# A change to a kernel

A Trainium2 kernel in raw Bass. Each change is traced through the code before it is run; then its result is given, and at the end why.

## The inputs

From the reference program:

~~~python
D_MODEL = 1024
BATCH = 1
SEQ = 2048
DEPTH = 1
D_MIX = D_MODEL
HEAD_DIM = 64
W_A = D_MIX // 4
W_B = D_MIX // 4
W_C = D_MIX - W_A - W_B
N_HEADS_A = W_A // HEAD_DIM
N_Q_HEADS = W_C // HEAD_DIM
GQA_GROUP = 4
N_KV_HEADS = N_Q_HEADS // GQA_GROUP
KV_W = N_KV_HEADS * HEAD_DIM
CHUNK = 128
CONV_WIDTH = 31
CONV_PAD = CONV_WIDTH // 2
WINDOW = 128
BLOCK = 128
N_BUCKETS = 32
MAX_DISTANCE = 128
LN_EPS = 1e-5
NEG_INF = -1e30
DEEPNORM_ALPHA = (2 * DEPTH) ** 0.25
DEEPNORM_BETA = (8 * DEPTH) ** -0.25
SPLITS = (W_A, W_A, W_A,
          W_B, W_B, W_B,
          W_C, KV_W, KV_W, W_C)
D_IN = 3 * W_A + 3 * W_B + 2 * W_C + 2 * KV_W
ATTN_WIDTH = 3 * D_MODEL // 4
N_ATTN_HEADS = ATTN_WIDTH // HEAD_DIM
CONV_WIDTH_2 = D_MODEL - ATTN_WIDTH
MIX_WIDTH = ATTN_WIDTH + CONV_WIDTH_2
IN_WIDTH = 4 * ATTN_WIDTH + 4 * CONV_WIDTH_2
CONV_K = 3
DILATED_PATTERNS = ((128, 1), (512, 4), (2048, 16))
ROPE_THETA = 10000.0
NORM_EPS = 1e-6
_drawn_inputs = setup_inputs
def setup_inputs(seed=0):
    out = dict(first_inputs(seed))
    for name, value in second_inputs(seed + 1).items():
        if name != "x":
            out[name + "_2"] = value
    return out
def setup_inputs(seed=0):
    import zlib
    import numpy as np
    out = dict(_drawn_inputs(seed))
    spreads = {}
    factors = {'gmlp_ln_g': 7.308,
     'gmlp_ln_b': 8.0,
     'b_spatial': 3.601,
     'conv_b': 8.0,
     'conv_ln_g': 6.17,
     'conv_ln_b': 8.0,
     'attn_sink': 64.0,
     'rel_bias': 3.238,
     'norm_pre_g_2': 3.735,
     'norm_post_g_2': 46.444}
    for name, (base, spread) in spreads.items():
        noise = np.random.default_rng([zlib.crc32(name.encode()), seed]).standard_normal(out[name].shape)
        drawn = base * np.exp(spread * noise) if base else spread * noise
        out[name] = __import__('jax').numpy.asarray(drawn.astype(out[name].dtype))
    for name, factor in factors.items():
        out[name] = (out[name] * factor).astype(out[name].dtype)
    return out
~~~

## The kernel

This version passes the check below. Parts that the changes do not touch are left out, as marked.

~~~python
import itertools
import concourse.bass as bass
from concourse import mybir
F32 = mybir.dt.float32
FR = mybir.dt.float32r
FH = mybir.dt.float16
BF = mybir.dt.bfloat16
ALU = mybir.AluOpType
ACT = mybir.ActivationFunctionType
S, D = 2048, 1024
NT = S // 128
NEG = -1e30
LN_EPS = 1e-5
# ... lines 14 to 19 stand in the diff
class Sem:
    def __init__(self, h):
        self.h, self.n, self.base = h, 0, 0
    def up(self, by=1):
        self.n += by
        return self.h, by
    def at(self, k):
        return self, (self.base + k if k > 0 else 0)
    def now(self):
        return self, self.n
# ... lines 30 to 32 left out
    def wait_ge(self, sem, value):
        if self.seen.get(sem, 0) < value:
            self.seen[sem] = value
            self.e.wait_ge(sem.h, value)
def two_block_program(nc, A, out, ctx, stack):
    pe, act, dve, pool, sp = (Engine(e) for e in (nc.tensor, nc.scalar, nc.vector, nc.gpsimd, nc.sync))
# ... lines 39 to 42 left out
    def sem(name):
        if name not in named:
            kind = kind_of(name)
            old = spare.get(kind)
            named[name] = old.pop() if old else Sem(ctx.enter_context(nc.semaphore(f"{name}_{next(serial)}")))
            named[name].base = named[name].n
        return named[name]
    def sems(name, n):
        return [sem(f"{name}{i}") for i in range(n)]
# ... lines 52 to 66 left out
    def scratch(name, shape, dt=F32):
        return nc.dram_tensor("scr_" + name, shape, dt, kind="Internal").ap()
    def f(ap):
        return ap.bitcast(F32)
    def sb(name, shape, dt=F32, scope=ctx):
        return scope.enter_context(nc.sbuf_tensor(name, shape, dt))
    def sbs(name, n, shape, dt=F32, scope=ctx):
        return [sb(f"{name}{i}", shape, dt, scope) for i in range(n)]
    banks = [ctx.enter_context(nc.psum_tensor(f"bank{i}", [128, 512], F32)) for i in range(8)]
    bank_free = [(sem("p_mm"), 0)] * 8
    class Banks:
        def __init__(self, ids):
            self.ids, self.n = ids, 0
        def take(self, freed):
            b = self.ids[self.n % len(self.ids)]
            self.n += 1
            before, bank_free[b] = bank_free[b], freed
            return banks[b], before
    ident = sb("ident", [128, 128])
    sink = sb("sink", [128, 8])
    gT = sb("gT", [128, 8])
    bT = sb("bT", [128, 8])
    g2T = sb("g2T", [128, 8])
# ... lines 90 to 92 left out
    cw2 = sb("cw2", [128, 2, 3])
# ... lines 94 to 97 left out
    FIRST, REST = (c_first, 48), (c_rest, 128)
    POWER = (g_set, 1)
    def sp_first_constants():
        for dst, src in ((ident[:], A["c_ident"]), (gT[:], A["ln_in_g"].rearrange("(t p) -> p t", p=128)),
                         (bT[:], A["ln_in_b"].rearrange("(t p) -> p t", p=128))):
            nc.sync.dma_start(dst, src, allow_slow_non_contiguous=True).then_inc(*c_first.up(16))
    def sp_other_constants():
        pairs = [(sink[:], A["attn_sink"].partition_broadcast(128).rearrange("p a h -> p (a h)")),
                 (g2T[:], A["norm_pre_g_2"].rearrange("(t p) -> p t", p=128)),
                 (bs[:], A["b_spatial"][0].rearrange("h i -> i h")),
                 (cb[:], A["conv_b"][0].rearrange("(c p) -> p c", p=128))]
# ... lines 109 to 111 left out
        for dst, src in pairs:
# ... lines 113 to 115 left out
        ins = None
# ... lines 117 to 186 left out
    def norm_stage(tag, scope, src, gain, shift, gain_ready, x_ready, late, xh, xl, keep, wts, outs, heads, ones):
# ... lines 188 to 199 left out
        vr = sbs(f"{tag}vr", 2, [128, 512], F32, scope)
# ... lines 201 to 205 left out
        work = [("load", 0)]
# ... lines 207 to 219 left out
        for item in work:
# ... lines 221 to 235 left out
        def sp_fetch(g):
            for t in range(4):
# ... lines 238 to 245 stand in the diff
                dve.wait_ge(*x_in[t].at(16 * (g + 1)))
# ... lines 247 to 250 left out
                dve.wait_ge(*d_st.now())
# ... lines 252 to 413 left out
        d_z, d_cg, d_tap, d_si, d_ug, d_row = sem("d_z"), sem("d_cg"), sem("d_tap"), sem("d_si"), sem("d_ug"), sem("d_row")
        fbuf, tbuf = sbs("s1s", 3, [128, 512], F32, scope), sbs("s1st", 2, [128, 512], F32, scope)
        ain, acc = sb("ain", [128, S + 30], scope=scope), sb("acc", [128, S], scope=scope)
# ... lines 417 to 419 left out
        work, taps, n_bias, n_conv, n_ug = [], [], 0, -1, -1
# ... lines 421 to 444 left out
        for at, item in enumerate(work):
# ... lines 446 to 616 left out
        d_si, d_st, d_nm, d_ws, d_vl, d_sp, d_cb = (sem("d_" + n) for n in ("si", "st", "nm", "ws", "vl", "sp", "cb"))
# ... lines 618 to 624 left out
        rows = {n: sb("row" + n, [128, 256], scope=scope) for n in ("ag", "ab", "cg", "cb")}
        work, open_ = [], [["ws", 0, 0]]
# ... lines 627 to 656 left out
        for at, item in enumerate(work):
# ... lines 658 to 750 left out
                    nc.vector.scalar_tensor_tensor(fbuf[i % 2][:], tbuf[t][:], 1.0, plan["bank", 1, i][0][:], ALU.add, ALU.mult).then_inc(*d_si.up())
# ... lines 752 to 867 left out
        kT = [sb(f"kT{n}", [128, S], FR, scope) for n in ("A", "B", "l")]
# ... lines 869 to 872 left out
        sm, pr = sbs("sm", 3, [128, 384], F32, scope), sbs("pr", 5, [128, 384], F32, scope)
        pth, ptl = sbs("pth", 4, [128, 384], FH, scope), sbs("ptl", 4, [128, 384], FH, scope)
        mx = sbs("mx", 3, [128, 5, 8], F32, scope)
        wo = OutWeights("wo", scope, A["w_out"][0], 128, 1, wo_hi, wo_lo)
        q_in, g_in, k_in, b_in, v_in = sems("q", 2), sems("cg", 3), sems("k1", 4), sems("b1", 4), sems("v1", 4)
        p_s, p_pt, p_o = sem("p_s"), sem("p_pt"), sem("p_o")
        a_ph, a_ex, a_sk = sem("a_ph"), sem("a_ex"), sem("a_sk")
        d_mx, d_pl, d_nm, d_y, d_ns = sem("d_mx"), sem("d_pl"), sem("d_nm"), sem("d_y"), sem("d_ns")
        g_y, g_w = sem("g_y"), sem("g_w")
        wo.split_by(g_w, 2)
        N = 8 * NT
        units = []
        sbk, tbk, obk = Banks([0, 1, 2, 3]), Banks([4, 5]), Banks([6, 7])
# ... lines 886 to 1052 left out
    def project_stage(scope, Y, wo):
# ... lines 1054 to 1057 left out
        xr = sbs("xr", 5, [128, D], F32, scope)
        st, mv, rs = sb("stP", [128, 5, 12], scope=scope), sb("mvP", [128, 5, 2], scope=scope), sb("rsP", [128, 5], scope=scope)
        y_in, x_in, x_out, c_in, x_last = sems("yin", 3), sems("xr", 5), sems("xo", 5), sem("ld0"), sem("x1last")
        p_tr, p_mm = sem("p_tr"), sem("p_mm")
        a_yh = sem("a_yh")
        d_yl, d_rs, d_z, d_st, d_fn = sem("d_yl"), sem("d_rs"), sem("d_z"), sem("d_st"), sem("d_fn")
        g_bc, g_rs, g_pw, g_fn = sem("g_bc"), sem("g_rs"), sem("g_pw"), sem("g_fn")
        tbk, mbk = Banks([0, 1, 2, 3]), Banks([4, 5, 6, 7])
        t_bank, m_bank = {}, {}
        for n in range(NT):
# ... lines 1068 to 1073 stand in the diff
                pe.wait_ge(*before)
                pe.wait_ge(*y_in[n % 3].at(16 * (n // 3 + 1)))
                for c in range(4):
                    src = yin[n % 3][:, 128 * c:128 * c + 128] if h == 0 else Y[:, n, 128 * c:128 * c + 128]
                    ins = nc.tensor.transpose(bank[:, 128 * c:128 * c + 128], src, ident[:])
                ins.then_inc(*p_tr.up())
        def pe_program():
            pe_turn(0)
            for n in range(NT):
# ... lines 1083 to 1086 left out
                for h in range(2):
# ... lines 1088 to 1091 left out
                    products(bank[:], lambda c: (yh[:, c, :], yl[:, c, :]), lambda c: (wo.hi[:, c, cs], wo.lo[:, c, cs]), 8).then_inc(*p_mm.up())
        def act_program():
            for n in range(NT):
                for h in range(2):
                    act.wait_ge(*p_tr.at(2 * n + h + 1))
# ... lines 1097 to 1103 stand in the diff
        def dve_turn(n):
# ... lines 1105 to 1170 left out
        def sp_program():
# ... lines 1172 to 1175 left out
            sp_fetch(2)
# ... lines 1177 to 1183 stand in the diff
        pool_program()
# ... lines 1185 to 1191 stand in the diff
        p_mm, a_q, a_qh, d_rp, d_ql = sem("p_mm"), sem("a_q"), sem("a_qh"), sem("d_rp"), sem("d_ql")
        hbuf, lbuf = sbs("s2sh", 2, [128, 512], FR, scope), sbs("s2sl", 2, [128, 512], FR, scope)
        cosT, sinT = sb("cosT", [128, S], scope=scope), sb("sinT", [128, S], scope=scope)
        qf, qr = sbs("qf", 3, [128, 512], F32, scope), sbs("qr", 2, [128, 512], F32, scope)
        bk, tiles = Banks(range(8)), []
        for n in range(6):
            dst, r0, scale = ((q2h, q2l), 256 * n, -0.125) if n < 3 else ((k2h, k2l), 256 * (n - 3), 1.0)
# ... lines 1199 to 1203 left out
        N = len(tiles)
# ... lines 1205 to 1220 left out
        def act_split(m):
            act.wait_ge(*d_rp.at(3 * m + 3))
            act.wait_ge(*h_out[m % 2].at(16 * (m // 2)))
            act.wait_ge(*d_ql.at(m - 1))
            nc.scalar.activation(hbuf[m % 2][:], qf[m % 3][:], ACT.Copy).then_inc(*a_qh.up())
# ... lines 1226 to 1242 stand in the diff
        def sp_store(m):
            x = tiles[m]
            dh, dl = (d[x["r"]:x["r"] + 128, x["c"]:x["c"] + 512] for d in x["dst"])
            sp.wait_ge(*a_qh.at(m + 1))
            nc.sync.dma_start(dh, f(hbuf[m % 2][:])).then_inc(*h_out[m % 2].up(16))
# ... lines 1248 to 1268 left out
    def gate_stage(scope, wts, first, xh, xl):
        begin()
        s_out, h_out, l_out = sems("sf", 3), sems("sh", 2), sems("sl", 2)
        p_mm = sem("p_mm")
        a_hc, a_t, a_bh = sem("a_hc"), sem("a_t"), sem("a_bh")
# ... lines 1274 to 1280 stand in the diff
        for n, (what, c) in enumerate(kinds):
# ... lines 1282 to 1295 left out
        def pe_program():
            for x in tiles:
# ... lines 1298 to 1300 left out
                pe_dense(x["kind"], x["step"], x["g"], first + x["n"], wts, xh, xl, bank).then_inc(*p_mm.up())
        def act_program():
# ... lines 1303 to 1312 stand in the diff
                    nc.scalar.activation(tbuf[x["t"]][:], bank[:], ACT.Tanh, scale=0.5).then_inc(*a_t.up())
                    if what == "bt":
# ... lines 1315 to 1317 left out
                        nc.scalar.activation(hbuf[(k - 1) % 2][:], tbuf[x["t"]][:], ACT.Copy).then_inc(*a_bh.up())
        def dve_program():
            for x in tiles:
                bank, what, k, c = x["bank"][0], x["what"], x["k"], x["c"]
# ... lines 1322 to 1341 stand in the diff
                    nc.vector.tensor_tensor(acc[:, s:s + 512], bank[:], acc[:, s:s + 512], ALU.mult).then_inc(*d_bg.up())
                elif what == "bt":
                    tb, hb, lb = tbuf[x["t"]], hbuf[(k - 1) % 2], lbuf[(k - 1) % 2]
                    dve.wait_ge(*a_t.at(x["tk"]))
                    nc.vector.scalar_tensor_tensor(tb[:], tb[:], 1.0, bank[:], ALU.add, ALU.mult).then_inc(*d_bs.up())
# ... lines 1347 to 1378 left out
        pe_program()
# ... lines 1380 to 1402 stand in the diff
            nb = NT // d
            for g in range(16):
# ... lines 1405 to 1410 stand in the diff
            t = len(mixes)
            mixes.append(dict(j=j, q=quarter, final=final, by=by, t=t))
            mixing.append([t, [None] * delay + ["A"] + [None] * (3 if j < 5 else 0) + list("BCDEFG")])
        def mix_on(most, list_):
            for entry in mixing[:most]:
                part_ = entry[1].pop(0)
                if part_:
                    list_.append(("mix", entry[0], part_))
                if part_ == "G":
                    mixed[mixes[entry[0]]["j"], mixes[entry[0]]["q"]] = entry[0]
                if not entry[1]:
                    mixing.remove(entry)
        pair_parts, loading = [], []
        work += [("pair", 0, 4, k) for k in range(10)] + [("values", 0)] + [("pair", 0, 4, k) for k in range(10, 40)]
        def step(s):
# ... lines 1426 to 1431 left out
            if 0 <= s - 4 < N:
                work.append(("rest", s - 4))
            if 0 <= s - 6 < N:
# ... lines 1435 to 1457 stand in the diff
        def fetch_on(s_):
            while (5, s_ // 4) not in mixed:
                mix_on(2, later)
# ... lines 1461 to 1464 left out
        for n in range(NT):
# ... lines 1466 to 1469 left out
            if n + 2 < NT:
                fetch_on(n + 2)
            later.append(("project", n))
# ... lines 1473 to 1479 stand in the diff
        OPS = {"B": 3, "D": 5, "F": 4, "G": 6}
# ... lines 1481 to 1491 stand in the diff
                x = units[item[1]]
                if x["g"] % 2 == 0:
                    on_act = x["d"] < 16 and x["g"] % 4 == 2
                    n_row[not on_act] += 1
                    o_bank = obk.take(a_row.at(n_row[0]) if on_act else d_row.at(n_row[1]))
# ... lines 1497 to 1503 stand in the diff
                if part_ == "A":
                    m["slot"], m["k"] = len(mix_order) % 2, len(mix_order)
# ... lines 1506 to 1509 left out
                if part_ in OPS:
                    mix_n[m["by"]] += OPS[part_]
                    after[item[1], part_] = (g_mix if m["by"] == "pool" else d_mix).at(mix_n[m["by"]])
                if part_ == "G":
# ... lines 1514 to 1530 stand in the diff
            src = [kept[m["j"] % 2][:, 4 * m["q"]:4 * m["q"] + 4, :], c[:, :, 0, :], c[:, :, 1, :]]
            heads = [x[:, :, 0:130].rearrange("p t (h c) -> p t h c", h=2) for x in src]
            return src, heads, ce[k][:, 3], [ce[k][:, n] for n in range(3)], cd[k]
        def mix_ops(eng, e, m, part_, done):
# ... lines 1535 to 1554 left out
            elif part_ == "G":
# ... lines 1556 to 1562 left out
                e.tensor_tensor(V[0], V[0], V[2], ALU.add).then_inc(*done.up())
                gv = gt[m["slot"]][:].rearrange("p t (h c) -> p t h c", h=2)
                eng.wait_ge(*done.now())
                eng.wait_ge(*g_in[m["slot"]].at(16 * (m["k"] // 2 + 1)))
                e.tensor_tensor(gv, V[0], gv, ALU.mult).then_inc(*done.up())
# ... lines 1568 to 1591 stand in the diff
                bank, before = x["t"]
                pe.wait_ge(*before)
                pe.wait_ge(*a_ex.at(2 * u + 2))
                for hh in range(2):
                    for c in range(x["nk"]):
                        ins = nc.tensor.transpose(bank[:, w * hh + 128 * c:w * hh + 128 * c + 128], p[:, hh, 128 * c:128 * c + 128], ident[:])
# ... lines 1598 to 1617 left out
        def act_unit(item):
# ... lines 1619 to 1636 left out
            elif item[0] == "mix" and item[2] == "C":
                m = mixes[item[1]]
                act.wait_ge(*after[item[1], "B"])
                nc.scalar.activation(ce[m["slot"]][:, 0:3], ce[m["slot"]][:, 0:3], ACT.Exp).then_inc(*a_mix.up())
        def dve_unit(item):
            if item[0] == "scores":
                u, x = item[1], units[item[1]]
                w, row = x["w"], row_of(x)
# ... lines 1645 to 1653 stand in the diff
                w = 2 * x["w"]
                dve.wait_ge(*a_ph.at(u + 1))
                nc.vector.scalar_tensor_tensor(ptl[u % 3][:, 0:w], x["t"][0][:, 0:w], PSCALE, pth[u % 3][:, 0:w], ALU.mult, ALU.subtract).then_inc(*d_pl.up())
# ... lines 1657 to 1662 left out
            elif item[0] == "mix":
                m, part_ = mixes[item[1]], item[2]
                src, _, M, _, _ = mix_views(m)
                if part_ == "B":
# ... lines 1667 to 1673 left out
                    dve.wait_ge(*d_min.now())
                    nc.vector.tensor_tensor(M, M, src[2][:, :, 130:132], ALU.min).then_inc(*d_min.up())
                elif part_ == "E":
                    dve.wait_ge(*after[item[1], "D"])
                    nc.vector.reciprocal(M, M).then_inc(*d_rec.up())
# ... lines 1679 to 1685 stand in the diff
                    if item[2] == "G":
                        pool.wait_ge(*after[item[1], "G"])
                        nc.gpsimd.dma_start(mix_dst(m), gt[m["slot"]][:]).then_inc(*yp[m["slot"]].up(16))
        def sp_unit(item):
            if item[0] == "pair":
                _, j, parts, k = item
                c, hh, part_ = k // 10, k % 10 // 5, k % 5
                cols = slice(S // parts * c, S // parts * c + S // parts)
                done = q0_in[c] if parts > 1 else qk_in[j % 2]
                rows, own, buf = slice(128 * j + 64 * hh, 128 * j + 64 * hh + 64), slice(64 * hh, 64 * hh + 64), qk[j % 2]
                half = slice(64 * (part_ // 2), 64 * (part_ // 2) + 64)
# ... lines 1697 to 1703 stand in the diff
                    nc.sync.dma_start(f(buf[2 + hh][half, cols]), k2h[rows, cols]).then_inc(*done.up(16))
# ... lines 1705 to 1742 stand in the diff
            elif item[0] == "mix" and item[2] == "G" and mixes[item[1]]["by"] == "dve":
# ... lines 1744 to 1755 stand in the diff
        wait_all(hand_over([g_mix, *yp, *cm_in, *g_in]))
        scope.__exit__(None, None, None)
        with stack() as sc:
# ... lines 1759 to 1762 left out
            xr, ybuf = sbs("x2r", 3, [128, D], F32, sc), sbs("yo", 3, [128, D], F32, sc)
# ... lines 1764 to 1852 left out
            def sp_out(item):
                if item[0] == "fetch":
# ... lines 1855 to 1861 left out
                    for dst, src in zip(yt[n % 3], (c2h, c2l)):
                        nc.sync.dma_start(f(dst[:, 6:8, :]), src[:, rows].rearrange("(c p) s -> p c s", p=128)).then_inc(*t_in[n % 3].up(16))
                    sp.wait_ge(*g_y2.at(n - 2))
                    nc.sync.dma_start(xr[n % 3][:], x1[rows, :]).then_inc(*x_in[n % 3].up(16))
                elif item[0] == "split" and item[1] + 2 < wp.n:
                    wp.sp_load(item[1] + 2)
# ... lines 1868 to 1874 stand in the diff
                sp_out(item)
# ... lines 1876 to 1895 left out
    x1 = scratch("x1", [S, D])
    toep, biasd = scratch("toep", [8, 512]), scratch("biasd", [128, 8, 384])
    q2h, q2l = scratch("q2h", [768, S]), scratch("q2l", [768, S])
    k2h, k2l = scratch("k2h", [768, S]), scratch("k2l", [768, S])
# ... lines 1900 to 1906 stand in the diff
    AU, AV, AG, BA, BB, BG, CQ, CK, CV, CG = 0, 256, 512, 768, 1024, 1280, 1536, 2048, 2176, 2304
# ... lines 1908 to 1918 left out
    def queries(p0):
        def dst(i):
            r, c = 128 * (p0 + i // 4), 512 * (i % 4)
            return qh[r:r + 128, c:c + 512], ql[r:r + 128, c:c + 512]
        return dst
    with stack() as sc:
# ... lines 1925 to 1931 stand in the diff
            wait_all(hand_over())
        with stack() as s2:
            spatial_stage(s2, wts, 9, xh, xl)
            wait_all(hand_over())
    with stack() as s1:
        Y = sb("Y", [128, NT, 512], scope=s1)
        wo_hi, wo_lo = (sb("wo" + n, [128, 8, D], FR, s1) for n in "hl")
        with stack() as sc:
# ... lines 1940 to 1946 stand in the diff
    chunks2 += [chunk("f", [(H2, 128), (C2, 128)]), chunk("f", [(B2, 128), (GC2, 128)]), chunk("n", [(G2, 256)]),
                chunk("f", [(H2 + 128, 128), (C2 + 128, 128)]), chunk("f", [(B2 + 128, 128), (GC2 + 128, 128)]),
                chunk("n", [(G2 + 256, 256)]), chunk("n", [(G2 + 512, 256)])]
    def values(c):
        return lambda i: v23[256 * i:256 * i + 256, 4 * VW * c:4 * VW * c + 4 * VW].rearrange("(u p) c -> p u c", p=128)
    with stack() as sc:
# ... lines 1953 to 1959 stand in the diff
            wait_all(hand_over())
        with stack() as s2:
# ... lines 1962 to 2002 left out
~~~

## The check

Each version is built for the chip and then run in the instruction-level simulator with its race detector on. The run must end, and the outputs must be finite and agree with the reference within bounds. A version can fail by a data race, a semaphore race, a deadlock, NaN or inf, wrong values, a read of memory that it has not written, or a refusal by the build. The simulator fills memory that was never written with NaN and refuses most reads of bytes that still belong to an earlier tile.

## Change 1, to the kernel above

~~~diff
--- before.py
+++ after.py
@@ -14,6 +14,7 @@
 RMS_EPS = 1e-6
 DEEPNORM = 2 ** 0.25
 PATTERNS = (1, 4, 16)
+STRIPES = {1: 16, 4: 4, 16: 1}
 PSCALE = 1024.0
 VW = 194
 PW = 132
@@ -238,8 +239,9 @@
                 r = (4 * g + t) * 128
                 if g > 0:
                     sp.wait_ge(*p_tr.at(8 * g))
-                elif x_ready is not None:
-                    sp.wait_ge(*x_ready[t])
+                elif t == 0:
+                    for token in x_ready:
+                        sp.wait_ge(*token)
                 nc.sync.dma_start(xs[t][:], src[r:r + 128, :]).then_inc(*x_in[t].up(16))
         def dve_scale(g):
             for t in range(4):
@@ -1068,6 +1070,8 @@
             for h in range(2):
                 t_bank[n, h] = tbk.take(d_yl.at(2 * n + h + 1))
                 m_bank[n, h] = mbk.take(d_z.at(2 * n + h + 1))
+        def x1_rows(n):
+            return x1.rearrange("(r t l) c -> t l r c", r=16, t=NT)[n]
         def pe_turn(n):
             for h in range(2):
                 bank, before = t_bank[n, h]
@@ -1097,7 +1101,7 @@
                     act.wait_ge(*p_mm.at(2 * (n - 2)))
                     nc.scalar.activation(yt[n % 3][0][:, 4 * h:4 * h + 4, :], t_bank[n, h][0][:].rearrange("p (k s) -> p k s", k=4), ACT.Copy).then_inc(*a_yh.up())
             act.wait_ge(*d_fn.at(NT + 2))
-            nc.scalar.dma_start(x1[128 * (NT - 1):S, :], xr[(NT - 1) % 5][:]).then_inc(*x_last.up(16))
+            nc.scalar.dma_start(x1_rows(NT - 1), xr[(NT - 1) % 5][:]).then_inc(*x_last.up(16))
         def dve_residual(n):
             dve.wait_ge(*x_in[n % 5].at(16 * (n // 5 + 1)))
             nc.vector.tensor_scalar(xr[n % 5][:], xr[n % 5][:], mu_in[:, n:n + 1], rs_in[:, n:n + 1], ALU.subtract, ALU.mult).then_inc(*d_rs.up())
@@ -1177,7 +1181,7 @@
             for n in range(NT):
                 if n > 0:
                     sp.wait_ge(*g_fn.at(2 * n))
-                    nc.sync.dma_start(x1[128 * (n - 1):128 * n, :], xr[(n - 1) % 5][:]).then_inc(*x_out[(n - 1) % 5].up(16))
+                    nc.sync.dma_start(x1_rows(n - 1), xr[(n - 1) % 5][:]).then_inc(*x_out[(n - 1) % 5].up(16))
                 if n + 3 < NT:
                     sp_fetch(n + 3)
         sp_program()
@@ -1185,7 +1189,7 @@
         dve_program()
         act_program()
         pe_program()
-        return [(x_out[t], x_out[t].base + 16) for t in range(4)]
+        return [s.now() for s in (*x_out, x_last)]
     def rope_stage(scope, wts, first, xh, xl):
         begin()
         h_out, l_out, r_in, c_in = sems("sh", 2), sems("sl", 2), sems("qr", 2), sem("ld0")
@@ -1226,17 +1230,18 @@
         def dve_program():
             for m in range(N):
                 x = tiles[m]
-                c, q, r = x["c"], qf[m % 3], qr[m % 2]
+                q, r = (b[:].rearrange("p (r l) -> p r l", r=4) for b in (qf[m % 3], qr[m % 2]))
+                cos, sin = (b[:].rearrange("p (l r) -> p r l", r=16)[:, 4 * x["g"]:4 * x["g"] + 4, :] for b in (cosT, sinT))
                 dve.wait_ge(*a_q.at(m + 1))
                 dve.wait_ge(*r_in[m % 2].at(64 * (m // 2 + 1)))
                 dve.wait_ge(*c_in.at(32))
-                nc.vector.tensor_tensor(q[:], q[:], cosT[:, c:c + 512], ALU.mult).then_inc(*d_rp.up())
-                nc.vector.tensor_tensor(r[:], r[:], sinT[:, c:c + 512], ALU.mult).then_inc(*d_rp.up())
+                nc.vector.tensor_tensor(q, q, cos, ALU.mult).then_inc(*d_rp.up())
+                nc.vector.tensor_tensor(r, r, sin, ALU.mult).then_inc(*d_rp.up())
                 dve.wait_ge(*d_rp.now())
-                nc.vector.tensor_tensor(q[:], q[:], r[:], ALU.add).then_inc(*d_rp.up())
+                nc.vector.tensor_tensor(q, q, r, ALU.add).then_inc(*d_rp.up())
                 dve.wait_ge(*a_qh.at(m + 1))
                 dve.wait_ge(*l_out[m % 2].at(16 * (m // 2)))
-                nc.vector.scalar_tensor_tensor(lbuf[m % 2][:], q[:], 1.0, f(hbuf[m % 2][:]), ALU.mult, ALU.subtract).then_inc(*d_ql.up())
+                nc.vector.scalar_tensor_tensor(lbuf[m % 2][:], qf[m % 3][:], 1.0, f(hbuf[m % 2][:]), ALU.mult, ALU.subtract).then_inc(*d_ql.up())
         def pool_program():
             for n in range(6):
                 wts.pool_split(first + n + 1)
@@ -1274,7 +1279,8 @@
         d_z, d_hc, d_cv, d_bg, d_bs, d_bl, d_si = (sem("d_" + n) for n in ("z", "hc", "cv", "bg", "bs", "bl", "si"))
         fbuf, tbuf = sbs("s3s", 3, [128, 512], F32, scope), sbs("s3st", 2, [128, 512], F32, scope)
         hbuf, lbuf = sbs("s3sh", 2, [128, 512], FR, scope), sbs("s3sl", 2, [128, 512], FR, scope)
-        uin, acc = sb("uin", [128, S + 2], scope=scope), sb("acc2", [128, S], scope=scope)
+        uin, acc = sb("uin", [128, 18, 128], scope=scope), sb("acc2", [128, S], scope=scope)
+        taps = uin[:].rearrange("p r l -> p (r l)")
         kinds = (("hc", 0), ("bg", 0), ("gate", 0), ("hc", 1), ("bg", 1), ("gate", 1), ("gate", 2))
         bk, tiles, t_n, t_free = Banks(range(8)), [], 0, [(p_mm, 0)] * 2
         count = dict.fromkeys(("ha", "hd", "ba", "bt", "gate"), 0)
@@ -1303,10 +1309,10 @@
             for x in tiles:
                 bank, what, k = x["bank"][0], x["what"], x["k"]
                 if what == "ha":
-                    s = 2 + 512 * (x["i"] % 4)
+                    i4 = 4 * (x["i"] % 4)
                     act.wait_ge(*p_mm.at(x["mm"]))
                     act.wait_ge(*d_cv.at(3 * x["c"]))
-                    nc.scalar.activation(uin[:, s:s + 512], bank[:], ACT.Copy).then_inc(*a_hc.up())
+                    nc.scalar.activation(uin[:, 2 + i4:6 + i4, :], bank[:].rearrange("p (r l) -> p r l", r=4), ACT.Copy).then_inc(*a_hc.up())
                 elif what in ("bt", "gate"):
                     act.wait_ge(*p_mm.at(x["mm"]))
                     act.wait_ge(*x["t_before"])
@@ -1322,20 +1328,24 @@
                 s = 512 * (x["i"] % 4)
                 if what == "ha" and x["i"] == 0:
                     dve.wait_ge(*d_cv.at(3 * c))
-                    nc.vector.memset(uin[:, 0:2], 0.0).then_inc(*d_z.up())
+                    nc.vector.memset(uin[:, 0:2, 0:1], 0.0).then_inc(*d_z.up())
                 elif what == "hd":
                     dve.wait_ge(*p_mm.at(x["mm"]))
                     dve.wait_ge(*a_hc.at(k))
-                    nc.vector.tensor_tensor(uin[:, 2 + s:514 + s], bank[:], uin[:, 2 + s:514 + s], ALU.mult).then_inc(*d_hc.up())
+                    i4 = 4 * (x["i"] % 4)
+                    own = uin[:, 2 + i4:6 + i4, :]
+                    nc.vector.tensor_tensor(own, bank[:].rearrange("p (r l) -> p r l", r=4), own, ALU.mult).then_inc(*d_hc.up())
                     if x["i"] == 7:
                         dve.wait_ge(*d_hc.now())
                         dve.wait_ge(*d_z.now())
+                        nc.vector.tensor_copy(uin[:, 0:2, 1:128], uin[:, 16:18, 0:127]).then_inc(*d_z.up())
+                        dve.wait_ge(*d_z.now())
                         dve.wait_ge(*REST)
                         dve.wait_ge(*d_bl.at(4 * c))
-                        nc.vector.tensor_scalar(acc[:], uin[:, 0:S], cw2[:, c, 0:1], None, ALU.mult).then_inc(*d_cv.up())
+                        nc.vector.tensor_scalar(acc[:], taps[:, 0:S], cw2[:, c, 0:1], None, ALU.mult).then_inc(*d_cv.up())
                         for m in range(1, 3):
                             dve.wait_ge(*d_cv.now())
-                            nc.vector.scalar_tensor_tensor(acc[:], uin[:, m:m + S], cw2[:, c, m:m + 1], acc[:], ALU.mult, ALU.add).then_inc(*d_cv.up())
+                            nc.vector.scalar_tensor_tensor(acc[:], taps[:, 128 * m:128 * m + S], cw2[:, c, m:m + 1], acc[:], ALU.mult, ALU.add).then_inc(*d_cv.up())
                 elif what == "ba":
                     dve.wait_ge(*p_mm.at(x["mm"]))
                     dve.wait_ge(*d_cv.at(3 * c + 3))
@@ -1380,23 +1390,25 @@
     def dilated_stage(late_scope, out_dst):
         begin()
         kept = sbs("kept", 2, [128, NT, PW], F32, late_scope)
+        part_rows = sbs("prow", 2, [128, NT, PW], F32, late_scope)
         cm, gt = sbs("cm", 2, [128, 4, 2, PW], F32, late_scope), sbs("gt", 2, [128, 4, 128], F32, late_scope)
         ce, cd = sbs("ce", 2, [128, 4, 4, 2], F32, late_scope), sbs("cd", 2, [128, 4, 4, 2], F32, late_scope)
         wp = OutWeights("wp", late_scope, A["w_out_2"], 256, 2, None, None)
         scope = stack().__enter__()
-        qk = [[sb(f"qk{n}{i}", [128, S], FR, scope) for n in ("qA", "qB", "kA", "kB", "lA", "lB")] for i in range(2)]
+        qk = [[sb(f"qk{n}{i}", [128, S], FR, scope) for n in ("qA", "qB", "kA", "kB", "l")] for i in range(2)]
+        qd = [sbs(f"qd{i}", 2, [128, 4, 128], FR, scope) for i in range(3)]
         vr = sbs("v2", 2, [128, 16, 2 * VW], BF, scope)
-        ob = sbs("ob", 4, [128, 4, PW], F32, scope)
         sm, pr = sbs("s2m", 3, [128, 2, 256], F32, scope), sbs("p2r", 4, [128, 2, 256], F32, scope)
         pth, ptl = sbs("p2h", 3, [128, 512], FH, scope), sbs("p2l", 3, [128, 512], FH, scope)
-        mask2 = sb("mask2", [128, 256], scope=scope)
-        m_in, qk_in, q0_in, v_in, o_out = sem("ld0"), sems("qk", 2), sems("qk0", 4), sems("v2", 2), sems("ob", 4)
+        mask = {d: sb(f"mask{d}", [128, 256], scope=scope) for d in PATTERNS}
+        m_in, qk_in, q0_in, v_in, o_out = sem("ld0"), sems("qk", 2), sems("qk0", 4), sems("v2", 2), sems("ob", 2)
         cm_in, g_in, yp, yo = sems("cm", 2), sems("gt", 2), sems("yp", 2), sems("yo", 2)
         p_s, p_pt, p_o = sem("p_s"), sem("p_pt"), sem("p_o")
         a_ph, a_ex, a_row, a_mix = sem("a_ph"), sem("a_ex"), sem("a_row"), sem("a_mix")
-        d_mx, d_pl, d_row, d_min, d_rec, d_mix = (sem("d_" + n) for n in ("mx", "pl", "row", "min", "rec", "mix"))
-        g_zero, g_mix = sem("g_zero"), sem("g_mix")
-        pairs = [(j, d) for j in range(6) for d in (PATTERNS if j < 5 else PATTERNS[::-1])]
+        d_mx, d_pl, d_row, d_min, d_rec, d_mix, d_mask = (sem("d_" + n) for n in ("mx", "pl", "row", "min", "rec", "mix", "mask"))
+        g_q, g_mix = sem("g_q"), sem("g_mix")
+        ORDER = PATTERNS[::-1]
+        pairs = [(j, d) for j in range(6) for d in (ORDER if j < 5 else ORDER[::-1])]
         N = 16 * len(pairs)
         units = []
         for n, (j, d) in enumerate(pairs):
@@ -1405,6 +1417,10 @@
                 r, b = g // nb, g % nb
                 nk = 2 if b else 1
                 units.append(dict(n=n, j=j, d=d, g=g, r=r, b=b, nk=nk, w=128 * nk, v0=r * nb + b - nk + 1))
+        fours = [u for u in range(0, N, 4) if units[u]["d"] < 16]
+        for n, u in enumerate(fours):
+            for x in units[u:u + 4]:
+                x["of4"] = n
         work, later, mixing, n_mix = [], [], [], 0
         mixes, mixed = [], {}
         def mix(j, quarter, final, delay, by, list_):
@@ -1435,23 +1451,25 @@
                 work.append(("gather", s - 6))
                 x = units[s - 6]
                 j, d, g = x["j"], x["d"], x["g"]
-                if g == 15 and d == 16 and j < 5:
+                if g == 15 and d == 1 and j < 5:
                     for quarter in range(4):
                         mix(j, quarter, quarter == 3, 9 * quarter, "pool", work)
-                if j == 5 and d == 1 and g % 4 == 3:
+                if j == 5 and d == 16 and g % 4 == 3:
                     mix(j, g // 4, False, 0, "pool" if g == 3 else "dve", work)
         for s in range(N):
             n, g = s // 16, s % 16
             j, d = pairs[n]
             step(s)
-            mix_on(2 if (j, d) == (5, 1) else 4, work)
+            mix_on(2 if (j, d) == (5, 16) else 4, work)
             if g == 6 and n + 1 < len(pairs):
                 work.append(("values", n + 1))
-            if g == 7 and d == 1:
+            if s % 2 == 0 and s - s % 4 + 8 in fours:
+                work.append(("reorder", s - s % 4 + 8, s % 4 // 2))
+            if g == 7 and d == 16:
                 loading = [("pair", j + 1, 1, k) for k in range(10)] if j + 1 < 6 else []
             if (j, d, g) == (5, 4, 0):
                 work += [("weights", 0), ("weights", 1)]
-            if (g + 16 * PATTERNS.index(d) if d < 16 else 0) >= 8 and g % 2 == 0 and loading:
+            if (g + 16 * ORDER.index(d) if d > 1 else 0) >= 8 and g % 2 == 0 and loading:
                 work.append(loading.pop(0))
         for s in range(N, N + 6):
             step(s)
@@ -1473,7 +1491,10 @@
             mix_on(2, later)
             mix_on(2, later)
         later.append(("finish", NT - 1))
-        sbk, tbk, obk = Banks([0, 1, 2, 3]), Banks([4, 5]), Banks([6, 7])
+        tbk, obk = Banks([4, 5]), Banks([6, 7])
+        s_before = bank_free[0:4]
+        bank_free[0:4] = [d_mx.at(2 * N)] * 4
+        ob_n, ob_free, parts_at = [0, 0], [], {}
         n_ob, n_row, row_at, o_bank, values_at, v_n = 0, [0, 0], {}, None, {}, [0, 0]
         after, mix_n, stored, y_n = {}, {"pool": 0, "dve": 0}, {}, {"pool": [0, 0], "dve": [0, 0]}
         mix_order, min_n, act_n = {}, 0, 0
@@ -1481,11 +1502,16 @@
         for item in work + later:
             if item[0] == "scores":
                 x = units[item[1]]
-                x["s"] = sbk.take(d_mx.at(2 * item[1] + 2))
-                if x["d"] > 1:
-                    if x["g"] % 4 == 0:
-                        n_ob += 1
+                u = item[1]
+                x["s"] = [banks[u // 2 % 2 * 2 + hh][:, 256 * (u % 2):256 * (u % 2) + x["w"]] for hh in range(2)]
+                x["s_before"] = s_before if u < 4 else [d_mx.at(2 * (u - 4) + 4)]
+                if x["d"] < 16:
+                    n_ob += x["g"] == 0
                     x["ob"] = n_ob - 1
+                    if x["g"] == 0:
+                        ob_free.append(o_out[x["ob"] % 2].at(ob_n[x["ob"] % 2]))
+                        ob_n[x["ob"] % 2] += 16 * STRIPES[x["d"]]
+                        parts_at.setdefault(x["j"], []).append(o_out[x["ob"] % 2].at(ob_n[x["ob"] % 2]))
             elif item[0] == "turn":
                 units[item[1]]["t"] = tbk.take(d_pl.at(item[1] + 1))
             elif item[0] == "gather":
@@ -1497,7 +1523,7 @@
                 x["o"], x["row_by"], x["rows"] = o_bank, on_act, (a_row.at(n_row[0]), d_row.at(n_row[1]))
             elif item[0] == "values":
                 n = item[1]
-                v_n[n % 2] += 16 * (4 if pairs[n][1] == 4 else 1)
+                v_n[n % 2] += 16 * STRIPES[pairs[n][1]]
                 values_at[n] = v_in[n % 2].at(v_n[n % 2])
             elif item[0] == "mix":
                 m, part_ = mixes[item[1]], item[2]
@@ -1514,17 +1540,22 @@
                     y_n[m["by"]][m["slot"]] += 16
                     stored[item[1]] = (yp if m["by"] == "pool" else yo)[m["slot"]].at(y_n[m["by"]][m["slot"]])
         mix_of = {(m["j"], m["q"]): m["t"] for m in mixes}
+        def blocks(x, d):
+            return x.rearrange("p (r t l) -> p t r l", t=NT, l=8 * d)
+        def stripes(x, d):
+            return x.rearrange("(r t l) c -> r l t c", t=NT, l=8 * d)
         def before_row(x):
-            if x["d"] == 1:
+            if x["d"] == 16:
                 return after[mix_of[x["j"] - 2, 3], "G"] if x["j"] >= 2 else d_mx.at(0)
-            return o_out[x["ob"] % 4].at(16 * (x["ob"] // 4))
+            return ob_free[x["ob"]]
+        def out_of(x):
+            return kept[x["j"] % 2] if x["d"] == 16 else part_rows[x["ob"] % 2]
         def row_of(x):
-            return kept[x["j"] % 2][:, x["g"], :] if x["d"] == 1 else ob[x["ob"] % 4][:, x["g"] % 4, :]
+            return out_of(x)[:, x["g"], :]
         def rows_of(x):
-            g = x["g"]
-            return kept[x["j"] % 2][:, g - 1:g + 1, 0:130] if x["d"] == 1 else ob[x["ob"] % 4][:, g % 4 - 1:g % 4 + 1, 0:130]
+            return out_of(x)[:, x["g"] - 1:x["g"] + 1, 0:130]
         def own_rows(m):
-            n = next(n for n, p in enumerate(pairs) if p == (m["j"], 1))
+            n = next(n for n, p in enumerate(pairs) if p == (m["j"], 16))
             return 16 * n + (15 if m["j"] < 5 else 4 * m["q"] + 3)
         def mix_views(m):
             c, k = cm[m["slot"]], m["slot"]
@@ -1568,24 +1599,31 @@
         def mix_dst(m):
             return y2[512 * m["q"]:512 * m["q"] + 512, 128 * m["j"]:128 * m["j"] + 128].rearrange("(t p) c -> p t c", p=128)
         def pe_unit(item):
-            if item[0] == "scores":
-                u, x = item[1], units[item[1]]
-                j, d, w, buf = x["j"], x["d"], x["w"], qk[x["j"] % 2]
-                bank, before = x["s"]
+            if item[0] == "scores" and item[1] % 2 == 0:
+                two = units[item[1]:item[1] + 2]
+                x = two[1]
+                j, d, buf = x["j"], x["d"], qk[x["j"] % 2]
                 if j == 0:
-                    for c in range(x["g"] // 4 + 1 if d == 1 else 4):
+                    for c in range(x["g"] // 4 + 1 if d == 16 else 4):
                         pe.wait_ge(*q0_in[c].at(160))
                 else:
                     pe.wait_ge(*qk_in[j % 2].at(160 * ((j + 1) // 2)))
-                pe.wait_ge(*g_zero.at(4))
-                pe.wait_ge(*before)
-                q0, k0 = x["r"] + d * 128 * x["b"], x["r"] + d * 128 * (x["b"] - x["nk"] + 1)
-                qc, kc = slice(q0, q0 + d * 127 + 1, d), slice(k0, k0 + d * (w - 1) + 1, d)
-                for hh in range(2):
-                    dst = bank[:, 256 * hh:256 * hh + w]
-                    nc.tensor.matmul(dst, buf[hh][:, qc], buf[2 + hh][:, kc], start=True, stop=False)
-                    ins = nc.tensor.matmul(dst, buf[hh][:, qc], buf[4 + hh][:, kc], start=False, stop=True)
-                ins.then_inc(*p_s.up())
+                if d < 16:
+                    pe.wait_ge(*g_q.at(2 * (x["of4"] + 1)))
+                for before in two[0]["s_before"]:
+                    pe.wait_ge(*before)
+                for x in two:
+                    for second in (False, True):
+                        for hh in range(2):
+                            g, k0 = x["g"], x["g"] - x["nk"] + 1
+                            dst = x["s"][hh].rearrange("p (t r l) -> p t r l", t=x["nk"], l=8 * d)
+                            q = buf[hh][:, 128 * g:128 * g + 128] if d == 16 else qd[x["of4"] % 3][hh][:, g % 4, :]
+                            own = slice(64 * hh, 64 * hh + 64)
+                            if second:
+                                ins = nc.tensor.matmul(dst, q[own], blocks(buf[4][:], d)[own, k0:g + 1], start=False, stop=True)
+                            else:
+                                nc.tensor.matmul(dst, q, blocks(buf[2 + hh][:], d)[:, k0:g + 1], start=True, stop=False)
+                ins.then_inc(*p_s.up(2))
             elif item[0] == "turn":
                 u, x = item[1], units[item[1]]
                 w, p = x["w"], pr[u % 4]
@@ -1645,9 +1683,9 @@
                 dve.wait_ge(*p_s.at(u + 1))
                 dve.wait_ge(*a_ex.at(2 * (u - 2)))
                 dve.wait_ge(*before_row(x))
-                dve.wait_ge(*m_in.at(16))
+                dve.wait_ge(*d_mask.at(2))
                 for hh in range(2):
-                    nc.vector.tensor_tensor_reduce(sm[u % 3][:, hh, 0:w], x["s"][0][:, 256 * hh:256 * hh + w], mask2[:, 256 - w:256], 1.0, -NEG,
+                    nc.vector.tensor_tensor_reduce(sm[u % 3][:, hh, 0:w], x["s"][hh], mask[x["d"]][:, 256 - w:256], 1.0, -NEG,
                                                    ALU.add, ALU.min, row[:, 130 + hh:131 + hh]).then_inc(*d_mx.up())
             elif item[0] == "rest":
                 u, x = item[1], units[item[1]]
@@ -1679,7 +1717,16 @@
                 if m["by"] == "dve" and part_ in OPS:
                     mix_ops(dve, nc.vector, m, part_, d_mix)
         def pool_unit(item):
-            if item[0] == "mix":
+            if item[0] == "reorder":
+                _, u, hh = item
+                x = units[u]
+                j, d, g, n = x["j"], x["d"], x["g"], x["of4"]
+                if n >= 3:
+                    pool.wait_ge(*p_s.at(fours[n - 3] + 4))
+                for token in [q.at(160) for q in q0_in] if j == 0 else [qk_in[j % 2].at(160 * ((j + 1) // 2))]:
+                    pool.wait_ge(*token)
+                nc.gpsimd.tensor_copy(qd[n % 3][hh][:].rearrange("p t (r l) -> p t r l", l=8 * d), blocks(qk[j % 2][hh][:], d)[:, g:g + 4]).then_inc(*g_q.up())
+            elif item[0] == "mix":
                 m = mixes[item[1]]
                 if m["by"] == "pool" and item[2] in OPS:
                     mix_ops(pool, nc.gpsimd, m, item[2], g_mix)
@@ -1697,7 +1744,7 @@
                 if j >= 2:
                     sp.wait_ge(*p_s.at(48 * (j - 1)))
                 if part_ == 4:
-                    nc.sync.dma_start(f(buf[4 + hh][own, cols]), k2l[rows, cols]).then_inc(*done.up(16))
+                    nc.sync.dma_start(f(buf[4][own, cols]), k2l[rows, cols]).then_inc(*done.up(16))
                 elif part_ % 2 == 0:
                     nc.sync.dma_start(f(buf[hh][half, cols]), (q2h, q2l)[hh ^ (part_ // 2)][rows, cols]).then_inc(*done.up(16))
                 else:
@@ -1705,38 +1752,32 @@
             elif item[0] == "values":
                 n = item[1]
                 j, d = pairs[n]
-                nb, c = NT // d, 2 * VW * j
+                c = 2 * VW * j
                 if n >= 2:
                     sp.wait_ge(*p_o.at(16 * (n - 1)))
-                if d == 16:
-                    nc.sync.dma_start(vr[n % 2][:], v23.rearrange("(p r) c -> p r c", r=16)[:, :, c:c + 2 * VW]).then_inc(*v_in[n % 2].up(16))
-                else:
-                    view = v23.rearrange("(b p r) c -> r p b c", p=128, r=d)
-                    for r in range(d):
-                        nc.sync.dma_start(vr[n % 2][:, r * nb:r * nb + nb, :], view[r][:, :, c:c + 2 * VW]).then_inc(*v_in[n % 2].up(16))
+                for r in range(STRIPES[d]):
+                    nc.sync.dma_start(vr[n % 2][8 * d * r:8 * d * r + 8 * d, :, :], stripes(v23[:, c:c + 2 * VW], d)[r]).then_inc(*v_in[n % 2].up(16))
             elif item[0] == "weights":
                 wp.sp_load(item[1])
             elif item[0] == "gather":
                 u, x = item[1], units[item[1]]
                 j, d, g = x["j"], x["d"], x["g"]
-                if g % 4 == 3 and d > 1:
-                    p = part[PATTERNS.index(d) - 1][j]
-                    dst = (p.rearrange("(b p r) c -> r p b c", p=128, r=4)[g // 4] if d == 4 else
-                           p.rearrange("(p r) c -> p r c", r=16)[:, g - 3:g + 1, :])
+                if g == 15 and d < 16:
                     for token in x["rows"]:
                         sp.wait_ge(*token)
                     sp.wait_ge(*d_mx.at(2 * u + 2))
-                    nc.sync.dma_start(dst, ob[x["ob"] % 4][:]).then_inc(*o_out[x["ob"] % 4].up(16))
+                    for r in range(STRIPES[d]):
+                        nc.sync.dma_start(stripes(part[d][j], d)[r], out_of(x)[8 * d * r:8 * d * r + 8 * d, :, :]).then_inc(*o_out[x["ob"] % 2].up(16))
             elif item[0] == "mix" and item[2] == "A":
                 m = mixes[item[1]]
                 j, q, k, slot = m["j"], m["q"], m["k"], m["slot"]
                 rows = slice(512 * q, 512 * q + 512)
-                for i in range(4):
-                    sp.wait_ge(*o_out[i].at(16 * (2 * j + 2)))
+                for token in parts_at[j]:
+                    sp.wait_ge(*token)
                 if k >= 2:
                     sp.wait_ge(*after[mix_order[k - 2], "G"])
-                for n in range(2):
-                    nc.sync.dma_start(cm[slot][:, :, n, :], part[n][j][rows, :].rearrange("(t p) c -> p t c", p=128)).then_inc(*cm_in[slot].up(16))
+                for n, d in enumerate((4, 1)):
+                    nc.sync.dma_start(cm[slot][:, :, n, :], part[d][j][rows, :].rearrange("(t p) c -> p t c", p=128)).then_inc(*cm_in[slot].up(16))
                 if k >= 2:
                     sp.wait_ge(*stored[mix_order[k - 2]])
                 nc.sync.dma_start(gt[slot][:], sg2[rows, 128 * j:128 * j + 128].rearrange("(t p) c -> p t c", p=128)).then_inc(*g_in[slot].up(16))
@@ -1744,12 +1785,14 @@
                 m = mixes[item[1]]
                 sp.wait_ge(*after[item[1], "G"])
                 nc.sync.dma_start(mix_dst(m), gt[m["slot"]][:]).then_inc(*yo[m["slot"]].up(16))
-        def pool_zeros():
-            for buf in qk:
-                for hh in range(2):
-                    nc.gpsimd.memset(f(buf[4 + hh][64 - 64 * hh:128 - 64 * hh, :]), 0.0).then_inc(*g_zero.up())
-        nc.sync.dma_start(mask2[:], A["c_mask2"]).then_inc(*m_in.up(16))
-        pool_zeros()
+        nc.sync.dma_start(mask[16][:], A["c_mask2"]).then_inc(*m_in.up(16))
+        for d in (4, 1):
+            for r in range(STRIPES[d]):
+                nc.sync.dma_start(sm[d // 4][8 * d * r:8 * d * r + 8 * d, 0, :], A["c_mask2"].rearrange("(l r) k -> r l k", r=STRIPES[d])[r]).then_inc(*m_in.up(16))
+        dve.wait_ge(*m_in.at(16 * 21))
+        for d in (4, 1):
+            nc.vector.tensor_copy(mask[d][:].rearrange("p (t r l) -> p t r l", t=2, l=8 * d),
+                                  sm[d // 4][:, 0, :].rearrange("p (t l r) -> p t r l", t=2, l=8 * d)).then_inc(*d_mask.up())
         for program in (sp_unit, pool_unit, dve_unit, act_unit, pe_unit):
             for item in work:
                 program(item)
@@ -1868,7 +1911,7 @@
                 elif item[0] == "finish":
                     n = item[1]
                     sp.wait_ge(*g_y2.at(n + 1))
-                    nc.sync.dma_start(out_dst[128 * n:128 * n + 128, :], ybuf[n % 3][:]).then_inc(*o2_out[n % 3].up(16))
+                    nc.sync.dma_start(out_dst.rearrange("(l r) c -> r l c", r=16)[n], ybuf[n % 3][:]).then_inc(*o2_out[n % 3].up(16))
             nc.sync.dma_start(pg[:], A["norm_post_g_2"].partition_broadcast(128)).then_inc(*pg_in.up(16))
             for item in later:
                 sp_unit(item)
@@ -1900,7 +1943,7 @@
     v23 = scratch("v23", [S, 12 * VW], BF)
     sg2 = scratch("sg2", [S, 768])
     c2h, c2l = scratch("c2h", [256, S]), scratch("c2l", [256, S])
-    part = [[scratch(f"part{i}_{j}", [S, PW]) for j in range(6)] for i in range(2)]
+    part = {d: [scratch(f"part{d}_{j}", [S, PW]) for j in range(6)] for d in (4, 1)}
     y2 = scratch("y2", [S, 768])
     def chunk(kind, cols, fast=False, scale=1.0):
         return dict(kind=kind, cols=cols, fast=fast, scale=scale)
@@ -1925,7 +1968,7 @@
         xh, xl = sb("xh", [128, 8, S], FR, sc), sb("xl", [128, 8, S], FR, sc)
         wts = Weights("w1", sc, A["w_in"][0], chunks1)
         with stack() as s2:
-            norm_stage("a", s2, x, gT, bT, FIRST, None, False, xh, xl, True, wts, (keys_or_values, queries(0), queries(2)), (4, 2), False)
+            norm_stage("a", s2, x, gT, bT, FIRST, (), False, xh, xl, True, wts, (keys_or_values, queries(0), queries(2)), (4, 2), False)
             wait_all(hand_over())
         with stack() as s2:
             conv_stage(s2, wts, 3, xh, xl)
@@ -1940,7 +1983,7 @@
             wo = window_stage(sc, Y, wo_hi, wo_lo)
             wait_all(hand_over())
         with stack() as sc:
-            x1_first = project_stage(sc, Y, wo)
+            x1_done = project_stage(sc, Y, wo)
     Q2, K2, V2, G2, H2, B2, C2, GC2 = 0, 768, 1536, 2304, 3072, 3328, 3584, 3840
     chunks2 = [chunk("n", [(V2 + 256 * c, 256)], True) for c in range(3)]
     chunks2 += [chunk("f", [(at + 256 * c, 256)]) for at in (Q2, K2) for c in range(3)]
@@ -1953,7 +1996,7 @@
         xh, xl = sb("xh2", [128, 8, S], FR, sc), sb("xl2", [128, 8, S], FR, sc)
         wts = Weights("w2", sc, A["w_in_2"], chunks2)
         with stack() as s2:
-            norm_stage("b", s2, x1, g2T, None, REST, x1_first, True, xh, xl, False, wts, [values(c) for c in range(3)], (2, 4), True)
+            norm_stage("b", s2, x1, g2T, None, REST, x1_done, True, xh, xl, False, wts, [values(c) for c in range(3)], (2, 4), True)
             wait_all(hand_over())
         with stack() as s2:
             rope_stage(s2, wts, 3, xh, xl)
~~~

### Trace

1. Hunks in order.
- `STRIPES` added.
- `sp_fetch` waits on all `x_ready` tokens at g=0, t=0.
- `x1_rows` permutes the x1 stores; project_stage returns `now()` of `x_out` and `x_last`.
- rope: cos and sin are read through permuted views.
- gate: `uin` becomes [128,18,128], with a `taps` view, a halo copy and `d_z`.
- dilated: `part_rows`, `qd`, `mask[d]` added; `qk` goes from 6 to 5 tiles; `o_out` from 4 to 2; `g_q`, `d_mask`, `ORDER`, `fours`, "reorder" added.
- The roles of d=1 and d=16 swap in the schedule.
- Score banks are fixed to 0-3, with `s_before`; `ob_free`, `parts_at`, `v_n` change.
- Scores are issued in pairs with K=64 second matmuls.
- Pool gains copies into `qd`; value and part DMAs are striped; `pool_zeros` is removed; masks are staged through `sm`.
- The output store is permuted; `part` becomes a dict; call sites follow.

2. Token permutation. `(r t l)` with r=16, t=16 gives l=8. Partition p=16l'+r of tile n is token 128n+16l'+r and lands in row 128r+8n+l'. With l=8n+l', row 128r+l holds token 16l+r.
- Rope: group g holds r=4g..4g+3, and cos `(l r)` sliced at `4*g` matches. The line that defines `x["g"]` for rope tiles is left out.
- Output: tile n is r=n, and `out_dst "(l r) c -> r l c"[n]` inverts the permutation.
- x1 readers wait for every store's final count, which the scatter now requires.

3. Gate convolution. Slab 2+r holds token 16l+r. Tap m reads slab r+m, which is token offset m-2.
- Slabs 0 and 1 must hold residues 14 and 15 at l-1. The copy from `uin[:, 16:18, 0:127]` to `[0:2, 1:128]` supplies that, and the memset covers l=0.
- The copy follows `d_hc.now()` and is followed by `d_z.now()`. Source and destination are disjoint.
- For c=1 the memset waits on `d_cv.at(3)`, ahead of the copy on the same queue, so earlier tap reads are finished.

4. Block views. A column is 128R+L.
- d=16: l=128, r=1, so block t is R.
- d=1: l=8, block t is columns 128r+8t+l, tokens 128t+16l+r, with in-block order (r,l).
- d=4: column 512r+32t+l, with t=4a+b, R=4r+a, L=32b+l. The token is 512b+16l+4r+a, so residue a, block b, in-block index 4l+r. This agrees with `g // nb, g % nb`.
- Masks permute rows `(l r)` to `(r l)` and columns likewise. `stripes` uses the same `(r t l)`.
- With d=16 every unit has b=0 and nk=1.

5. Mask staging. `m_in` counts 1+4+16=21 DMAs, matching `16 * 21`. `sm[1]` and `sm[0]` are read by the copies, then overwritten by score units that first wait on `d_mask.at(2)`. That wait orders the reuse.

6. `qd` ring.
- For j<5 the order is 16, 4, 1, so `fours` starts at 16. The reorder for u is queued at s=u-8 (hh 0) and u-6 (hh 1), two `g_q` increments per four.
- j=5 runs 1, 4, 16: u=240 is queued at s=232 and 234. All fours are covered and in order.
- PE waits on `g_q.at(2*(of4+1))`; both units of a pair share `of4`.
- Slot reuse waits on `p_s.at(fours[n-3]+4)`. For n=3, fours[0]=16 gives 20 at s=20. Pair (18,19) brings `p_s` to 20 and needs only of4=0, so no cycle forms.
- Overwrite of `qk[j%2]` waits on `p_s.at(48*(j-1))`. The last Pool read of j-2's buffer gates scores counted within that value.
- At s=232, Pool waits for j=5's load. `loading` is set at g=7 of d=16 and popped at g=8,10,12,14, then six more times in d=4, which is all ten before d=1.

7. Score banks across trips. Units (0,1) use banks 0 and 1, (2,3) use banks 2 and 3, (4,5) use banks 0 and 1.
- u=4 waits on `d_mx.at(4)`, which covers units 0 and 1. DVE unit u waits on `p_s.at(u+1)`, and `up(2)` fires once on the last matmul, so both units of a bank are complete before DVE reads it.
- Does u+1's `start=True` harm u? Unit u has finished both matmuls by then, and the Trainium skill, "PSUM — Partial Sum Buffer", says the flag clears bits and not data.
- PE needs `d_mx` of u-3, whose `a_ex.at(2*(u-5))` depends on a scores item queued earlier. The exp lines are left out.

8. Row tiles in the scores. Second matmuls use partitions 0-63 (hh 0) and 64-127 (hh 1), which are different row tiles. The same page warns that different row tiles must not write one bank together.
- Sequence for a pair: full(b0), full(b1), rows 0-63(b0), rows 64-127(b1), then the same again.
- The two row tiles go to different banks. In each bank, the K=64 write shares rows with the K=128 write that precedes it and the one that follows it.
- `q[own]` holds the high part: `(q2h, q2l)[hh ^ (part_ // 2)]` puts q2h in half hh, and `buf[4][own]` starts at the same partition.
- The dropped term is ql times kl, which the old zeros also removed. No unwritten half remains, since both hh fill `buf[4]`.

9. Operand shapes. For d=1 with nk=2, the moving operand has free dims (2,16,8), three dims, and the output is contiguous at up to 256 columns within a bank. The stationary operand is contiguous, from `qd`. Is a GpSimd `tensor_copy` with float32r input and output legal? The Trainium skill does not say, so this stays open. Both operands are in SBUF.

10. `part_rows` and `o_out`.
- Run 0 (j0, d4) adds 64 on sem 0; run 1 (d1) adds 256 on sem 1. `ob_free` is the count before the run, so run 2 waits for 64, the whole of run 0.
- j=5: run 10 (d1) uses sem 0 and run 11 (d4) uses sem 1. Each wait is a full group total.
- The next stores on a semaphore depend on rows that waited on `ob_free`, so no other increments can meet the wait.
- The mix for j<5 is queued after gather g=15 of d=1, and the stores precede part A on SP. For j=5 the first mix follows unit 275, after the d=4 gather of unit 271.
- The store reads 132 columns. Columns 130-131 are ordered by `d_mx.at(2u+2)` and the rest by `x["rows"]`.

11. `kept`. j≥2 waits on mix (j-2, 3) "G". That mix starts about s=48(j-1)+5, with delay 27 plus 11 parts, ending about +43, before j starts at +48. For j=5, d=16 starts 32 steps later still. `v_n` adds 16, 64 or 256, matching the DMA loop, and reuse waits on `p_o.at(16*(n-1))`.

12. Space per partition. `qk` drops 16 KiB and `ob` drops 8448 B. Added: `part_rows` 16896 B, `qd` 12 KiB, masks 2 KiB. The net is about +6.3 KiB. The total cannot be formed, because `OutWeights` is left out.

13. Weighing. No certain fault follows from the printed lines. The open risks are a build refusal (space, or float32r on GpSimd) and a bank conflict check on the K=64 matmuls. The riskiest new access is the shared score bank. It is closed by `x["s_before"] = ... d_mx.at(2 * (u - 4) + 4)` taken from `two[0]`, together with `p_s.up(2)`. The forecast is a pass.

Verdict before the run: it passes the check (chance of passing: 62 in 100).

### Result

The version passed the check.

## Why change 1 passed

A near version failed with a data race:

~~~text
PsumBankConflict: PSUM bank conflict (core 0): DVE READ(bank0) and the earlier PE WRITE(bank0) both use PSUM bank 0, partitions 0-31, and nothing orders them: the earlier instruction is PE instruction #11538 and engine DVE is only synchronized with PE instructions through #11537.
Prior Instruction I-25455 :  PE Matmult out=[dt.float32@bank0_set+256:[[512, 128], [1, 128]]] in=[dt.float32r@qkkA0_set+128:[[2048, 128], [1, 128]], dt.float32r@qkqA0_set+128:[[2048, 128], [1, 128]]] start_tensor_calc=True stop_tensor_calc=False tile_size=(128, 128) tile_position=(0, 0) 
[cut]
~~~

From that version to this one:

~~~diff
--- before.py
+++ after.py
@@ -1505,5 +1505,5 @@
                 u = item[1]
                 x["s"] = [banks[u // 2 % 2 * 2 + hh][:, 256 * (u % 2):256 * (u % 2) + x["w"]] for hh in range(2)]
-                x["s_before"] = s_before if u < 4 else [d_mx.at(2 * (u - 4) + 2)]
+                x["s_before"] = s_before if u < 4 else [d_mx.at(2 * (u - 4) + 4)]
                 if x["d"] < 16:
                     n_ob += x["g"] == 0
@@ -1600,7 +1600,8 @@
             return y2[512 * m["q"]:512 * m["q"] + 512, 128 * m["j"]:128 * m["j"] + 128].rearrange("(t p) c -> p t c", p=128)
         def pe_unit(item):
-            if item[0] == "scores":
-                u, x = item[1], units[item[1]]
-                j, d, w, buf = x["j"], x["d"], x["w"], qk[x["j"] % 2]
+            if item[0] == "scores" and item[1] % 2 == 0:
+                two = units[item[1]:item[1] + 2]
+                x = two[1]
+                j, d, buf = x["j"], x["d"], qk[x["j"] % 2]
                 if j == 0:
                     for c in range(x["g"] // 4 + 1 if d == 16 else 4):
@@ -1610,14 +1611,18 @@
                 if d < 16:
                     pe.wait_ge(*g_q.at(2 * (x["of4"] + 1)))
-                for before in x["s_before"]:
+                for before in two[0]["s_before"]:
                     pe.wait_ge(*before)
-                g, k0 = x["g"], x["g"] - x["nk"] + 1
-                for hh in range(2):
-                    dst = x["s"][hh].rearrange("p (t r l) -> p t r l", t=x["nk"], l=8 * d)
-                    q = buf[hh][:, 128 * g:128 * g + 128] if d == 16 else qd[x["of4"] % 3][hh][:, g % 4, :]
-                    own = slice(64 * hh, 64 * hh + 64)
-                    nc.tensor.matmul(dst, q, blocks(buf[2 + hh][:], d)[:, k0:g + 1], start=True, stop=False)
-                    ins = nc.tensor.matmul(dst, q[own], blocks(buf[4][:], d)[own, k0:g + 1], start=False, stop=True)
-                ins.then_inc(*p_s.up())
+                for x in two:
+                    for second in (False, True):
+                        for hh in range(2):
+                            g, k0 = x["g"], x["g"] - x["nk"] + 1
+                            dst = x["s"][hh].rearrange("p (t r l) -> p t r l", t=x["nk"], l=8 * d)
+                            q = buf[hh][:, 128 * g:128 * g + 128] if d == 16 else qd[x["of4"] % 3][hh][:, g % 4, :]
+                            own = slice(64 * hh, 64 * hh + 64)
+                            if second:
+                                ins = nc.tensor.matmul(dst, q[own], blocks(buf[4][:], d)[own, k0:g + 1], start=False, stop=True)
+                            else:
+                                nc.tensor.matmul(dst, q, blocks(buf[2 + hh][:], d)[:, k0:g + 1], start=True, stop=False)
+                ins.then_inc(*p_s.up(2))
             elif item[0] == "turn":
                 u, x = item[1], units[item[1]]
~~~

The weak place is the new score layout: `banks[u // 2 % 2 * 2 + hh][:, 256 * (u % 2):...]` puts units u and u+1 in the same banks at different columns. The deciding rule comes from the Trainium skill, "PSUM — Partial Sum Buffer": two engines in one bank and quadrant collide even at disjoint columns. The message applies the same rule.

In the near version each unit ended in `ins.then_inc(*p_s.up())`, so DVE's `p_s.at(u + 1)` passed at 1 after unit 0. The message's write, #11538, is `bank0_set+256` with `qkqA0_set+128` and start set, which fits unit 1's first matmul for hh 0 (units 97 and 193 have the same operands). DVE is synchronized through #11537, likely unit 0's last matmul. The read is likely unit 0's reduce over columns 0-127.

The passing version issues both units together, and `ins.then_inc(*p_s.up(2))` fires only on the pair's last matmul. DVE therefore enters banks 0 and 1 only after all eight writes.

The reverse direction is closed by `d_mx.at(2 * (u - 4) + 4)`. Pair (4,5) waits for 4, the reduces of units 0 and 1. The near version's `+ 2` waited for 2, which does not by itself order unit 1's read before unit 4's write (not run).

The trace in hindsight. Step 7 decided it: `up(2)` on the pair's last matmul and `d_mx.at(4)` for u=4, the lines that differ from the near version.

Step 11 is false in "delay 27 plus 11 parts, ending about +43". The entry holds 27 + 1 + 3 + 6 = 37 items, so 10 parts, and starting at +5 "G" falls at +41. The conclusion stands.

The result settles the build doubts (space in step 12, the float32r GpSimd copy in step 9), and the detector accepted the K=64 matmuls of step 8. None of this was run on a chip. Steps 2, 6, 7, 10 and 12 rested partly on left-out lines.

To carry over. When a change packs several units' matmul outputs into one PSUM bank at different columns, check that the count the reader waits for is reached only after the last of those writes to the bank, or that the later writes wait for the read. Check also that the next writer waits for every unit's read of it.
